# A change to a kernel

A Trainium2 kernel in Tile. Each change is traced through the code before it is run; then its result is given, and at the end why.

## The inputs

From the reference program:

~~~python
D_MODEL = 1024
BATCH = 1
SEQ = 512
DEPTH = 2
GRID_W = 64
CTX_LEN = 256
N_MIXERS = 2
N_MLA = (DEPTH + 1) // 2
N_HYENA = DEPTH // 2
MLA_HEADS = 16
QK_NOPE = 64
QK_ROPE = 32
QK_DIM = QK_NOPE + QK_ROPE
V_HEAD = 64
Q_LORA = 512
KV_LORA = 256
ROPE_THETA = 10000.0
Q_BLOCK = 128
HY_BANDS = 16
HY_POS_DIM = 1 + 2 * HY_BANDS
HY_FILTER_HIDDEN = 64
HY_DECAY_SLOW = math.log(100.0) / 1.5
HY_DECAY_FAST = math.log(100.0) / 0.3
HY_FILTER_INIT = 0.02
D_FF = 2816
EPS = 1e-6
F32 = jnp.float32
DEPTH_2 = 1
SSM_WIDTH = D_MODEL // 2
SSM_GROUP_SIZE = 16
SSM_GROUPS = SSM_WIDTH // SSM_GROUP_SIZE
SSM_STATE = 64
DT_MIN = 1e-3
DT_MAX = 1e-1
POOL_WIDTH = D_MODEL // 2
POOL_WINDOWS = (2, 4, 8, 16)
POOL_GROUPS = len(POOL_WINDOWS)
POOL_GROUP = POOL_WIDTH // POOL_GROUPS
N_IN = 2 * SSM_WIDTH + 2 * POOL_WIDTH + 2 * D_MODEL
_drawn_inputs = setup_inputs
def setup_inputs(seed=0):
    out = dict(first_inputs(seed))
    for name, value in second_inputs(seed + 1).items():
        if name != "x":
            out[name + "_2"] = value
    return out
def setup_inputs(seed=0):
    import zlib
    import numpy as np
    out = dict(_drawn_inputs(seed))
    spreads = {}
    factors = {'mla_g_q': 8.0,
     'hy_b_out': 8.0,
     'ffn_conv_b': 2.734,
     'b_in_2': 7.982,
     'ssm_log_dt_2': 45.384,
     'ssm_lam_re_2': 64.0,
     'ssm_lam_im_2': 38.432,
     'ssm_b_re_2': 54.736,
     'ssm_b_im_2': 58.968,
     'ssm_c_re_2': 56.36,
     'ssm_c_im_2': 55.88,
     'ssm_b_glu_2': 54.767}
    for name, (base, spread) in spreads.items():
        noise = np.random.default_rng([zlib.crc32(name.encode()), seed]).standard_normal(out[name].shape)
        drawn = base * np.exp(spread * noise) if base else spread * noise
        out[name] = jnp.asarray(drawn.astype(out[name].dtype))
    for name, factor in factors.items():
        out[name] = (out[name] * factor).astype(out[name].dtype)
    return out
~~~

## The kernel

This version passes the check below. Parts that the changes do not touch are left out, as marked.

~~~python
import math
from contextlib import ExitStack
import numpy as np
import concourse.bass as bass
import concourse.tile as tile
from concourse import mybir
F32 = mybir.dt.float32
F32R = mybir.dt.float32r
AF = mybir.ActivationFunctionType
ALU = mybir.AluOpType
AX = mybir.AxisListType
PSUM = bass.MemoryType.PSUM
DRAM = bass.MemoryType.DRAM
D = 1024
L = 512
LC = 256
KT = 8
# ... lines 18 to 21 left out
QK_SCALE = 1.0 / math.sqrt(96)
# ... lines 23 to 33 left out
for _n, _w in [
    ("nmix", 16), ("nffn", 16), ("gq", 4), ("gkv", 2), ("hbin", 24), ("hcw", 72), ("hcb", 24),
    ("hbout", 8), ("fcw", 264), ("fcb", 88), ("fing", 8), ("ng2", 8), ("bin2", 32), ("ssmd", 4),
    ("bglu", 4), ("pscale", 4), ("fng2", 8), ("modb", 96),
# ... lines 38 to 40 left out
NVEC = _off
def _cols(v):
    return np.asarray(v).reshape(-1, 128).T
def host_inputs(inp):
    f = lambda n: np.asarray(inp[n])
    out = {}
    out["xT"] = f("x")[0].T.reshape(8, 128, 512)
    out["ctxT"] = f("ctx")[0].T.reshape(8, 128, 256)
    out["c2"] = np.stack([_cols(f("c")[0]), _cols(f("c_ctx"))], axis=2).reshape(128, 16)
    out["crow"] = f("c").reshape(1, 1024)
    vecs = {
        "nmix": _cols(f("norm_mix_g")), "nffn": _cols(f("norm_ffn_g")), "gq": _cols(f("mla_g_q")),
        "gkv": _cols(f("mla_g_kv")), "hbin": _cols(f("hy_b_in")), "hcw": _cols(f("hy_conv_w")),
# ... lines 54 to 56 left out
        "pscale": _cols(f("pool_scale_2")), "fng2": _cols(f("final_norm_g_2")), "modb": _cols(f("mod_b")),
    }
    out["vecs"] = np.concatenate([vecs[n] for n in VEC], axis=1)
    def blocks(w, kt):
        k, n = w.shape
        nm = n // 128
        a = w.reshape(kt, 128, nm, 128).transpose(2, 0, 1, 3).reshape(nm * kt, 128, 128)
# ... lines 64 to 70 stand in the diff
    rot = np.concatenate([np.arange(8, 16), np.arange(0, 8), np.arange(24, 32), np.arange(16, 24)])
    pe = wdkv[:, 256:]
    out["wdkv"] = blocks(np.concatenate([wdkv[:, :256], pe[:, rot], pe[:, rot], pe, pe], axis=1), 8)
    wuq = f("mla_w_uq")[0].reshape(512, 16, 96)
    wuq = np.concatenate([wuq, wuq[:, :, 64:][:, :, rot]], axis=2).reshape(512, 2048)
    out["wuq"] = blocks(wuq, 4)
    out["wuk"] = blocks(f("mla_w_uk")[0], 2)
    out["wuv"] = f("mla_w_uv")[0].reshape(2, 128, 4, 256).transpose(2, 1, 0, 3).reshape(4, 128, 512)
# ... lines 79 to 82 left out
    for l in range(2):
        b = blocks(wup[l], 8).reshape(2, 22, 128, 1024).transpose(1, 0, 2, 3)
        up.append(b.reshape(44, 128, 1024))
        for hf in range(2):
            dn.append(blocks(wdn[l][hf * 1408:(hf + 1) * 1408], 11))
# ... lines 88 to 90 left out
    for q, e in enumerate(((), (0,), (1, 2), (3, 4, 5, 6, 7))):
        order += [16 + 2 * q, 8 + 2 * q, 17 + 2 * q, 9 + 2 * q] + list(e)
    out["hyin"] = blocks(f("hy_w_in")[0], 8)[order]
    out["hyout"] = blocks(f("hy_w_out")[0], 8)
    out["fw1"] = f("hy_f_w1")[0]
    out["fw2"] = f("hy_f_w2")[0]
    out["fw3"] = f("hy_f_w3")[0]
    out["fvec"] = np.stack([f("hy_f_b1")[0], f("hy_f_freq1")[0], f("hy_f_b2")[0], f("hy_f_freq2")[0]], axis=1)
    out["decay"] = f("hy_decay")
    out["dbias"] = f("hy_d_bias")
# ... lines 101 to 115 left out
    def hc(a):
# ... lines 117 to 121 left out
def constants():
# ... lines 123 to 134 left out
    qtab = np.concatenate([np.ones((64, L)), cos, sin], axis=0) * QK_SCALE
    ktab = np.concatenate([sin, sin, cos, cos], axis=0)
# ... lines 137 to 142 left out
    out["zT"] = z.T.astype(np.float32)
    out["negt"] = (-t).reshape(128, 4).astype(np.float32)
# ... lines 145 to 149 left out
    fw = np.stack([c, s, -c, -s], axis=0).transpose(3, 0, 2, 1).reshape(128, 4, 4, 128)
    fw = np.concatenate([fw[:, 0], fw[:, 1], fw[:, 2, 2:], fw[:, 3, 2:]], axis=1).reshape(128, 1536)
    iv = (np.stack([c, s], axis=0) / 512.0).transpose(1, 0, 2, 3).reshape(128, 1024)
    out["fwt"] = fw.astype(np.float32)
    out["ivt"] = iv.astype(np.float32)
    out["ident"] = np.eye(128, dtype=np.float32)
    rc = []
    for win in (2, 4, 8, 16):
        rc.append(1.0 / np.minimum(pos + 1, win))
    out["rcnt"] = np.concatenate(rc).astype(np.float32).reshape(1, 2048)
    return out
def build(nc, tc, A, dbg=None):
    dbg = dbg or {}
    es = ExitStack()
    pe, act, dve = nc.tensor, nc.scalar, nc.vector
    def dump(name, ap):
        if name in dbg:
            nc.sync.dma_start(out=dbg[name], in_=ap)
    const = es.enter_context(tc.tile_pool(name="const", bufs=1))
    wp = es.enter_context(tc.tile_pool(name="wp", bufs=4))
    dram = es.enter_context(tc.tile_pool(name="dram", bufs=1, space=DRAM))
    vecs = const.tile([128, NVEC], F32, name="vecs")
    ident = const.tile([128, 128], F32, name="ident")
    ones = const.tile([128, 128], F32, name="ones")
    epst = const.tile([128, 1], F32, name="epst")
    mods = const.tile([128, 96], F32, name="mods")
# ... lines 176 to 183 stand in the diff
        o = VEC[name][0] + i
        return vecs[:, o:o + n]
    def low(n):
        return tc.high_priority(offset=-n)
    def opool(es_, name, bufs, **kw):
        if "space" not in kw:
            kw["reuse_waits"] = "tile"
        return es_.enter_context(tc.tile_pool(name=name, bufs=bufs, **kw))
    class Stream:
        def __init__(self, src, name, width=1024, ahead=1):
            self.src, self.name, self.blk, self.w, self.ahead = src, name, {}, width, ahead
        def load(self, b):
            if b in self.blk or b >= self.src.shape[0]:
                return
            w = self.w
            raw = wp.tile([128, w], F32, name=f"r_{self.name}_{b}", tag="raw")
            nc.sync.dma_start(out=raw, in_=self.src[b])
            hi = wp.tile([128, w], F32R, name=f"h_{self.name}_{b}", tag="whi")
            lo = wp.tile([128, w], F32R, name=f"l_{self.name}_{b}", tag="wlo")
            act.activation(hi, raw, AF.Copy)
            dve.tensor_tensor(out=lo, in0=raw, in1=hi.bitcast(F32), op=ALU.subtract)
            self.blk[b] = (hi, lo)
        def block(self, b):
            for i in range(self.ahead + 1):
                self.load(b + i)
            return self.blk[b]
        def unit(self, u):
            hi, lo = self.block(u // 8)
            o = (u % 8) * 128
            return hi[:, o:o + 128], lo[:, o:o + 128]
    def split(dsthi, dstlo, src):
        act.activation(dsthi, src, AF.Copy)
        dve.tensor_tensor(out=dstlo, in0=src, in1=dsthi.bitcast(F32), op=ALU.subtract)
    def mm3(ps, w, a, start, stop):
        pe.matmul(ps, w[0], a[0], start=start, stop=False)
        pe.matmul(ps, w[0], a[1], start=False, stop=False)
        pe.matmul(ps, w[1], a[0], start=False, stop=stop)
    def chunk(ps, ws, u0, acts, sl):
        n = len(acts)
        for k in range(n):
            mm3(ps, ws.unit(u0 + k), (acts[k][0][:, sl], acts[k][1][:, sl]), k == 0, k == n - 1)
    FULL = slice(0, L)
    HALVES = (slice(0, 256), slice(256, 512))
    def lead(pss, ws, u0s, acts):
        n = len(acts)
        for sl in HALVES:
            for k in range(n):
                for ps, u0 in zip(pss, u0s):
                    mm3(ps[:, sl], ws.unit(u0 + k), (acts[k][0][:, sl], acts[k][1][:, sl]), k == 0, k == n - 1)
    def stats(pp, tp, tiles, dim):
        w = tiles[0].shape[-1]
        accs = None
        for k, t in enumerate(tiles):
            sq = tp.tile([128, 256], F32, name=f"sq{k}", tag="sq", bufs=2)[:, :w]
            act.activation(sq, t, AF.Square)
            if accs is None:
                accs = sq
            else:
                a2 = tp.tile([128, 256], F32, name=f"sa{k}", tag="sa", bufs=2)[:, :w]
                dve.tensor_tensor(out=a2, in0=accs, in1=sq, op=ALU.add)
                accs = a2
        ps = pp.tile([128, L], F32, name="ps_st", tag="mm")
        pe.matmul(ps[:, :w], ones, accs, start=True, stop=True)
        sd = tp.tile([128, 256], F32, name="sd", tag="sd", bufs=1)[:, :w]
        act.activation(sd, ps[:, :w], AF.Sqrt, bias=epst, scale=1.0 / dim)
        rs = tp.tile([128, 256], F32, name="rs", tag="rs", bufs=3)[:, :w]
        dve.reciprocal(out=rs, in_=sd)
        return rs
    def affine(tp, t, rs, g, sh, hi, lo):
        w = t.shape[-1]
        y = tp.tile([128, 256], F32, name="ny", tag="ny", bufs=4)[:, :w]
        dve.scalar_tensor_tensor(out=y, in0=t, scalar=g, in1=rs, op0=ALU.mult, op1=ALU.mult)
        if sh is None:
            act.activation(hi, y, AF.Copy)
            dve.tensor_tensor(out=lo, in0=y, in1=hi.bitcast(F32), op=ALU.subtract)
        else:
            act.activation(hi, y, AF.Identity, bias=sh)
            dve.scalar_tensor_tensor(out=lo, in0=y, scalar=sh, in1=hi.bitcast(F32), op0=ALU.add, op1=ALU.subtract)
    def pair_tiles(pool, name, n, w=L, tag=None):
        his = [pool.tile([128, w], F32R, name=f"{name}h{k}", tag=tag or f"{name}h{k}") for k in range(n)]
        los = [pool.tile([128, w], F32R, name=f"{name}l{k}", tag=tag or f"{name}l{k}") for k in range(n)]
        return his, los
    def residual_gemm(pp, ws, acts, evac, u_of=lambda m: m * 8, klead=2, nhalf=2, nxt=None, after=None):
# ... lines 267 to 281 left out
        for i, sl in enumerate(HALVES):
            for m in range(KT - nhalf, KT):
                ps = pp.tile([128, L], F32, name="ps_r", tag="mm")
                chunk(ps[:, :256], ws, u_of(m), acts, sl)
                evac(m, sl, ps[:, :256])
            if after is not None:
                after(sl)
    def M(l, part, k=0, n=8):
        o = l * 48 + part * 8 + k
        return mods[:, o:o + n]
    gM0, gC0, gF0, gM1, gF1, gb1 = [moda[:, 8 * i:8 * i + 8] for i in range(6)]
    shc = moda[:, 48:56]
    def gain(dst, sc, g):
        dve.scalar_tensor_tensor(out=dst, in0=sc, scalar=1.0, in1=g, op0=ALU.add, op1=ALU.mult)
    def mod_row(mpool, cb, n):
        raw = mpool.tile([128, 1024], F32, name="mr", tag="mr", bufs=2)
        nc.sync.dma_start(out=raw, in_=A["modT"][n - 16])
        dve.tensor_tensor_reduce(raw, raw, cb, 1.0, 0.0, ALU.mult, ALU.add, mods[:, n:n + 1])
    def mod_bias(n0, n1):
        dve.tensor_tensor(out=mods[:, n0:n1], in0=mods[:, n0:n1], in1=V("modb", n0, n1 - n0), op=ALU.add)
    def load_cb(mpool):
        cb = mpool.tile([128, 1024], F32, name="cb")
        nc.sync.dma_start(out=cb, in_=A["crow"].broadcast_to([128, 1024]))
        act.activation(cb, cb, AF.Silu)
        return cb
    sc2 = const.tile([128, 16], F32, name="sc2")
    act.activation(sc2, c2, AF.Silu)
    es_a = ExitStack()
    rp = opool(es_a, "rp", 1, side="right")
    tp = opool(es_a, "tp0", 2, side="right")
    x0 = [rp.tile([128, L], F32, name=f"x0_{k}") for k in range(KT)]
    cts = [rp.tile([128, LC], F32, name=f"ct{k}") for k in range(KT)]
    def again(k, name):
        return rp.tile([128, L], F32, name=name, tag=f"x0_{k}")
    def againc(k, name):
# ... lines 317 to 330 stand in the diff
            dve.tensor_scalar(out=n, in0=a, scalar1=1.0 / TWO_PI, scalar2=0.25, op0=ALU.mult, op1=ALU.add)
            dve.tensor_scalar(out=n, in0=n, scalar1=MAGIC, scalar2=None, op0=ALU.add)
        else:
            dve.tensor_scalar(out=n, in0=a, scalar1=1.0 / TWO_PI, scalar2=MAGIC, op0=ALU.mult, op1=ALU.add)
        dve.tensor_scalar(out=n, in0=n, scalar1=MAGIC, scalar2=None, op0=ALU.subtract)
        r = tp.tile(shape, F32, name="rsr" + tag, tag="rsr" + tag, bufs=1)
        dve.scalar_tensor_tensor(out=r, in0=n, scalar=-C1, in1=a, op0=ALU.mult, op1=ALU.add)
        dve.scalar_tensor_tensor(out=r, in0=n, scalar=-C2, in1=r, op0=ALU.mult, op1=ALU.add)
        dve.scalar_tensor_tensor(out=r, in0=n, scalar=-C3, in1=r, op0=ALU.mult, op1=ALU.add)
        if quarter:
            dve.tensor_scalar(out=r, in0=r, scalar1=math.pi / 2, scalar2=None, op0=ALU.add)
        dve.tensor_scalar(out=r, in0=r, scalar1=PI32, scalar2=-PI32, op0=ALU.min, op1=ALU.max)
# ... lines 343 to 349 stand in the diff
            pe.matmul(ps[:64], wgt, src, start=True, stop=True)
            a = tp.tile([64, L], F32, name="fa", bufs=1)
            dve.tensor_scalar(out=a, in0=ps[:64], scalar1=fv[:, 2 * i:2 * i + 1], scalar2=fv[:, 2 * i + 1:2 * i + 2],
                              op0=ALU.add, op1=ALU.mult)
# ... lines 354 to 367 stand in the diff
            pe.matmul(ps[0:1], src[:, 0:1], fw3[:, cs], start=True, stop=True)
            dve.tensor_tensor(out=db[:, cs], in0=ps[0:1], in1=db[:, cs], op=ALU.add)
        w3a = hp.tile([64, 1024], F32, name="w3a")
        dve.tensor_tensor(out=w3a, in0=fw3[:, :1024], in1=fw3[:, 1024:], op=ALU.add)
        dve.tensor_tensor(out=fw3[:, :1024], in0=fw3[:, :1024], in1=fw3[:, 1024:], op=ALU.subtract)
        w3 = (w3a, fw3)
# ... lines 374 to 381 stand in the diff
                w = tp.tile([128, W], F32, name="win", bufs=4)
                act.activation(w, dec, AF.Exp, scale=t["nt"][:, r:r + 1])
                win.append(w)
            for ab in range(2):
                th, tl = [], []
                for r in range(4):
                    ps = pp.tile([128, L], F32, name="psh", tag="mm")
                    pe.matmul(ps[:, :W], src[:, r::4], w3[ab][:, cs], start=True, stop=True)
                    a = tp.tile([128, W], F32, name="ta")
                    dve.tensor_tensor(out=a, in0=ps[:, :W], in1=win[r], op=ALU.mult)
                    if r == 0:
                        dve.tensor_copy(a[0:1, :], db[:, cs])
                    h_ = tp.tile([128, W], F32R, name="tah", bufs=5)
                    l_ = tp.tile([128, W], F32R, name="tal", bufs=5)
# ... lines 396 to 401 stand in the diff
                m = ab
                s = 1 - ab
                for q, (ta, tb), ops in (
                    (0, ([(4 * m, 0), (4 * m + 2, 2)], [(4 * m + 1, 1), (4 * m + 3, 3)]), (ALU.add, ALU.subtract)),
                    (2, ([(4 * m, 0), (8 + 2 * m, 2)], [(4 * s + 1, 1), (9 + 2 * s, 3)]),
                     (ALU.add, ALU.subtract) if ab == 0 else (ALU.subtract, ALU.add)),
                ):
                    ps = pp.tile([128, 2, W], F32, name="pac", tag="mm")
                    acc(ps[:, 0], ta)
                    acc(ps[:, 1], tb)
                    sb = tp.tile([128, W], F32, name="sb")
                    act.activation(sb, ps[:, 1], AF.Copy)
                    for e in range(2):
# ... lines 415 to 526 stand in the diff
    ph.close()
    es_a.close()
    es_o = ExitStack()
    op_ = opool(es_o, "op", 1, side="right")
# ... lines 531 to 536 stand in the diff
    wuv = Stream(A["wuv"], "wuv", width=512, ahead=0)
    vt, Qt, Pt, Tt, Ot = {}, {}, {}, {}, {}
    def proj_v(qr, j):
        uvh, uvl = wuv.block(qr)
        ps = pp.tile([128, L], F32, name="psv", tag="pj")
        js = slice(j * 128, (j + 1) * 128)
        for k in range(2):
            w = slice(k * 256, (k + 1) * 256)
            pe.matmul(ps[:, :256], ckh[k][:, js], uvh[:, w], start=(k == 0), stop=False)
            pe.matmul(ps[:, :256], ckl[k][:, js], uvh[:, w], start=False, stop=False)
            pe.matmul(ps[:, :256], ckh[k][:, js], uvl[:, w], start=False, stop=(k == 1))
        v = ap_.tile([128, 4, 2, 64], F32R, name="v", bufs=12)
        p3 = ps[:, :256].rearrange("p (h d) -> p h d", h=4)
        act.activation(v[:, :, 0, :], p3, AF.Copy)
        dve.tensor_tensor(out=v[:, :, 1, :], in0=p3, in1=v[:, :, 0, :].bitcast(F32), op=ALU.subtract)
        vt[qr, j] = v
    def proj_k(h, part):
        cs = (slice(0, L), KC)[part]
        w_ = cs.stop - cs.start
        psk = pp.tile([128, L], F32, name="psk", tag="pj")
        for k in range(2):
            mm3(psk[:, :w_], wuk.unit(h + k), (ckh[k][:, cs], ckl[k][:, cs]), k == 0, k == 1)
        for e in range(2):
            b = (h + e) % 3
            act.activation(Kh[b][0:64, cs], psk[64 * e:64 * e + 64, :w_], AF.Copy)
            dve.tensor_tensor(out=Kl[b][0:64, cs], in0=psk[64 * e:64 * e + 64, :w_],
                              in1=Kh[b][0:64, cs].bitcast(F32), op=ALU.subtract)
    def proj_q(h):
        psq = pp.tile([128, L], F32, name="psq", tag="pj")
        chunk(psq, wuq, h * 4, cq, FULL)
        qf = ap_.tile([128, L], F32, name="qf", bufs=1)
        dve.tensor_tensor(out=qf, in0=psq, in1=qtab, op=ALU.mult)
        Qh = ap_.tile([128, L], F32R, name="Qh")
        Ql = ap_.tile([128, L], F32R, name="Ql")
        split(Qh, Ql, qf)
        Qt[h] = (Qh, Ql)
    def score(h, i):
        kb = h % 3
        Qh, Ql = Qt[h]
        qs = slice(i * 128, (i + 1) * 128)
        pss = pp.tile([128, 1024], F32, name="pss", tag="sc", bufs=2)
        for ks in (slice(0, L), KC):
# ... lines 579 to 581 left out
        nm = ap_.tile([128, 1], F32, name="nm", bufs=4)
        dve.tensor_reduce(out=nm, in_=pss[:, :NK], axis=AX.X, op=ALU.max, negate=True)
        p = ap_.tile([128, NK], F32, name="p", bufs=8)
        sm = ap_.tile([128, 1], F32, name="sm", bufs=4)
# ... lines 586 to 595 stand in the diff
        for i in range(4):
            pe.transpose(pst[:, i * 128:(i + 1) * 128], Pt[h, i][:, j * 128:(j + 1) * 128], ident)
        pth = ap_.tile([128, L], F32R, name="pth", bufs=4)
        ptl = ap_.tile([128, L], F32R, name="ptl", bufs=4)
        split(pth, ptl, pst)
        Tt[h, j] = (pth, ptl)
    def pv_(h, j):
# ... lines 603 to 606 left out
        pe.matmul(Ot[h], vw, pth, start=(j == 0), stop=False)
        pe.matmul(Ot[h], vw, ptl, start=False, stop=(j == 5))
        if j == 5:
            pso = Ot.pop(h)
# ... lines 611 to 625 stand in the diff
        vq = (h + 2) // 4 if (h % 4 >= 2 and h + 2 < H) else None
        steps = [
            (score, n1, (h + 1, 0)), (proj_q, n2, (h + 2,)), (trans, True, (h, 0)),
            (proj_k, kk, (h + 2, 0)), (trans, True, (h, 1)), (pv_, True, (h, 0)),
            (score, n1, (h + 1, 1)), (trans, True, (h, 2)), (pv_, True, (h, 1)), (trans, True, (h, 3)),
            (proj_v, vq is not None, (vq, 3 * (h % 2))), (pv_, True, (h, 2)),
            (score, n1, (h + 1, 2)), (trans, True, (h, 4)), (pv_, True, (h, 3)),
            (proj_k, kk, (h + 2, 1)), (trans, True, (h, 5)),
# ... lines 634 to 642 stand in the diff
    xp = opool(es, "xp", 1)
    xs = [xp.tile([128, L], F32, name=f"x{k}") for k in range(KT)]
    for k in range(KT):
        nc.sync.dma_start(out=xs[k], in_=A["xT"][k])
    H_ = opool(es, "H", 1)
    tp = opool(es, "tp", 2)
    pp = opool(es, "pp", 6, space=PSUM)
    def tmp(name, dt_=F32, shape=(128, L)):
        return tp.tile(list(shape), dt_, name=name, tag="tmp", bufs=8)
    ph = ExitStack()
    hp = opool(ph, "hpo", 1)
# ... lines 654 to 663 stand in the diff
            dve.scalar_tensor_tensor(out=xs[m][:, sl], in0=ps, scalar=g[:, m:m + 1], in1=xs[m][:, sl],
                                     op0=ALU.mult, op1=ALU.add)
        return ev
    def norm_after(g, sh, his, los):
        def after(sl):
            rs = stats(pp, tp, [t[:, sl] for t in xs], D)
            for k in range(KT):
                affine(tp, xs[k][:, sl], rs, g[:, k:k + 1], sh[:, k:k + 1], his[k][:, sl], los[k][:, sl])
        return after
    up = Stream(A["wup"][0], "up0")
    hh, hl = pair_tiles(H_, "h", KT)
    residual_gemm(pp, Stream(A["wo"], "wo"), list(zip(oh, ol)), resid(M(0, 2)), nxt=up,
                  after=norm_after(gF0, M(0, 3), hh, hl))
    dump("x1", xs[3])
    ph.close()
    es_o.close()
    def conv3(ps, o, w0, w1, w2, b):
        act.activation(o, ps, AF.Identity, scale=w1, bias=b)
        dve.scalar_tensor_tensor(out=o[:, 1:L], in0=ps[:, 0:L - 1], scalar=w0, in1=o[:, 1:L], op0=ALU.mult, op1=ALU.add)
        dve.scalar_tensor_tensor(out=o[:, 0:L - 1], in0=ps[:, 1:L], scalar=w2, in1=o[:, 0:L - 1], op0=ALU.mult, op1=ALU.add)
    def ffn(l, ws, hh, hl, after, nxt, bg):
        ph = ExitStack()
        hp = opool(ph, f"hpf{l}", 1)
        gen = bg(ph)
        hx = list(zip(hh, hl))
        def step(n):
            with low(60):
                for _ in range(n):
                    next(gen, None)
        def fcw(tap, ch):
            return V("fcw", l * 132 + tap * 44 + ch)
        first = [None]
        def pair(p):
            if p == 0:
                psa, psg, first[0] = [pp.tile([128, L], F32, name="psl", tag="mm") for _ in range(3)]
                lead([psa, psg, first[0]], ws, [0, 8, 16], hx)
            else:
                if p == 1:
                    psa = first[0]
                else:
                    psa = pp.tile([128, L], F32, name="psa", tag="mm")
                    chunk(psa, ws, p * 16, hx, FULL)
                psg = pp.tile([128, L], F32, name="psg", tag="mm")
                chunk(psg, ws, p * 16 + 8, hx, FULL)
            oa, og = tmp("oa"), tmp("og")
            for ps, o, ch in ((psa, oa, p), (psg, og, 22 + p)):
                conv3(ps, o, fcw(0, ch), fcw(1, ch), fcw(2, ch), V("fcb", l * 44 + ch))
            act.activation(og, og, AF.Silu)
            dve.tensor_tensor(out=oa, in0=oa, in1=og, op=ALU.mult)
            mh = hp.tile([128, L], F32R, name=f"mh{p}", tag="mh", bufs=12)
# ... lines 714 to 720 stand in the diff
            residual_gemm(pp, wd, ms, resid(M(l, 5)), u_of=lambda m: m * 11, **kw)
        ms = [pair(p) for p in range(12)]
        down(0, ms[:11], nhalf=0)
        ms = ms[11:] + [pair(p) for p in range(12, 22)]
        step(1000)
        down(1, ms, nxt=nxt, after=after)
        ph.close()
# ... lines 728 to 735 stand in the diff
        gain(gF1, M(1, 4), V("nffn", 8, 8))
        dve.tensor_tensor(out=gb1, in0=M(1, 2), in1=V("hbout", 0, 8), op=ALU.mult)
        yield
    hyw = Stream(A["hyin"], "hyin")
    h1, l1 = pair_tiles(H_, "h", KT)
    ffn(0, up, hh, hl, norm_after(gM1, M(1, 0), h1, l1), hyw, bg_mods)
    hh, hl = h1, l1
    dump("mods", mods[:, 16:96])
    dump("x2", xs[3])
    up = Stream(A["wup"][1], "up1")
    def hyena(ws, hh, hl, after, nxt):
        ph = ExitStack()
        hp = opool(ph, "hpy", 1)
        x1t = [hp.tile([128, L], F32, name=f"x1_{i}") for i in range(KT)]
        bi = hp.tile([128, 24], F32, name="bi")
        fx = hp.tile([128, 24, 2], F32, name="fx")
        ph2 = ExitStack()
        hp = opool(ph2, "hpy2", 1)
        ft = wp.tile([128, 1024], F32, name="ft2", tag="raw")
        iv = hp.tile([128, 1024], F32, name="iv")
        nc.sync.dma_start(out=ft, in_=A["fwt"][:, :1024])
        nc.sync.dma_start(out=iv, in_=A["ivt"])
        fth = hp.tile([128, 1024], F32R, name="fth2")
        ftl = hp.tile([128, 1024], F32R, name="ftl2")
        split(fth, ftl, ft)
        hcw = lambda t: V("hcw", t * 24, 24)
        dve.tensor_tensor(out=bi, in0=hcw(0), in1=hcw(1), op=ALU.add)
        dve.tensor_tensor(out=bi, in0=bi, in1=hcw(2), op=ALU.add)
        dve.tensor_tensor(out=bi, in0=bi, in1=V("hbin", 0, 24), op=ALU.mult)
        dve.tensor_tensor(out=bi, in0=bi, in1=V("hcb", 0, 24), op=ALU.add)
        dve.tensor_tensor(out=fx[:, :, 0], in0=hcw(0), in1=V("hbin", 0, 24), op=ALU.mult)
        dve.tensor_tensor(out=fx[:, :, 1], in0=hcw(2), in1=V("hbin", 0, 24), op=ALU.mult)
        hx = list(zip(hh, hl))
# ... lines 769 to 771 left out
        W = 256
# ... lines 773 to 775 left out
        def fft(q, vh, vl):
            t256 = lambda name, tag, bufs=1: hp.tile([128, W], F32, name=name, tag=tag, bufs=bufs)
            hf, cs = q // 2, slice((q % 2) * W, (q % 2) * W + W)
# ... lines 779 to 834 left out
                py = pp.tile([128, 4, 128], F32, name="py", tag="bg", bufs=2)
# ... lines 836 to 848 left out
        for q in range(4):
            vh = hp.tile([128, 4, W], F32R, name="vh", bufs=2)
            vl = hp.tile([128, 4, W], F32R, name="vl", bufs=2)
            for i2 in range(2):
                i = 2 * q + i2
                pv = pp.tile([128, L], F32, name="pv", tag="mm")
# ... lines 855 to 870 left out
                cs = slice(i2 * 128, i2 * 128 + 128)
# ... lines 872 to 876 left out
        hp = opool(ph2, "hpy3", 1)
# ... lines 878 to 888 left out
    hh, hl = h1, l1
# ... lines 890 to 901 left out
    def ssm_prep(ph):
        tp = opool(ph, "tps", 1)
        def big(name, shape=(128, 8, 8, 16)):
# ... lines 905 to 924 left out
        range_sin(tp, un, ang, [128, 16], tag="s")
        range_sin(tp, uc, ang, [128, 16], quarter=True, tag="s")
# ... lines 927 to 935 left out
        dve.reciprocal(out=rd, in_=den)
# ... lines 937 to 996 left out
        for _ in range(3):
# ... lines 998 to 1002 left out
        u0, u1 = [big(n, (128, 16, 32)) for n in ("du0", "du1")]
# ... lines 1004 to 1009 left out
        while n < NJ:
# ... lines 1011 to 1015 left out
            sh = [128, 16, n]
# ... lines 1017 to 1029 left out
    def after2(sl):
        acc = []
        for g in (None, 1):
            a = None
            for k in range(KT):
                sq = tp.tile([128, 256], F32, name=f"sq{k}", tag="sq", bufs=2)
# ... lines 1036 to 1038 left out
                else:
                    a2 = tp.tile([128, 256], F32, name=f"sa{k}", tag="sa", bufs=2)
                    dve.tensor_tensor(out=a2, in0=a, in1=sq, op=ALU.add)
                    a = a2
            ps = pp.tile([128, L], F32, name="ps_st", tag="mm")
# ... lines 1044 to 1050 left out
        rs = []
        for v in (v2, v1):
            act.activation(v, v, AF.Sqrt)
            r = tp.tile([128, 256], F32, name="rs", tag="rs", bufs=3)
# ... lines 1055 to 1064 left out
    ph = ExitStack()
    hp = opool(ph, "hp2", 1)
    hh, hl = h1, l1
    hx = list(zip(hh, hl))
# ... lines 1069 to 1073 left out
        ps = pp.tile([128, L], F32, name="psp", tag="mm")
        chunk(ps, ws, pos_[0], hx, FULL)
        pos_[0] += 8
        act.activation(out, ps, func, bias=V("bin2", m))
    p0 = [pp.tile([128, L], F32, name=f"pl{i}", tag="mm") for i in range(2)]
    lead(p0, ws, [0, 8], hx)
    for m in range(4):
# ... lines 1081 to 1086 left out
        act.activation(ua.rearrange("p s j -> p j s"), ps.rearrange("p (j s) -> p j s", s=T), AF.Identity,
                       bias=V("bin2", m))
# ... lines 1089 to 1178 left out
        ps = pp.tile([128, L], F32, name="psp", tag="mm")
# ... lines 1180 to 1219 left out
        ps = pp.tile([128, L], F32, name="psp", tag="mm")
        chunk(ps, wg, m * 4, list(zip(ygh, ygl)), FULL)
        gt = tmp("gt")
        act.activation(gt, ps, AF.Sigmoid, bias=V("bglu", m))
# ... lines 1224 to 1248 left out
    def after3(sl):
        rs = stats(pp, tp, [t[:, sl] for t in xs], D)
# ... lines 1251 to 1271 left out
~~~

## The check

Each version is built for the chip and then run in the instruction-level simulator with its race detector on. The run must end, and the outputs must be finite and agree with the reference within bounds. A version can fail by a data race, a semaphore race, a deadlock, NaN or inf, wrong values, a read of memory that it has not written, or a refusal by the build. The simulator fills memory that was never written with NaN and refuses most reads of bytes that still belong to an earlier tile. Tile gives a tile its slot at its first write; tiles of one tag take their slots in the order in which the code first writes them, while other ready work may be reordered; a deadlock over slots is found when the kernel is built.

## Change 1, to the kernel above

~~~diff
--- before.py
+++ after.py
@@ -64,7 +64,7 @@
         a = a.reshape(nm * kt // 8, 8, 128, 128).transpose(0, 2, 1, 3)
         return a.reshape(nm * kt // 8, 128, 1024)
     mw = f("mod_w")
-    out["mod0"] = mw[0][:, :2048].reshape(8, 128, 2, 1024).transpose(0, 2, 1, 3).reshape(16, 128, 1024)
+    out["mod0"] = mw[0][:, :2048].reshape(8, 128, 2, 2, 512).transpose(3, 0, 1, 2, 4).reshape(16, 128, 1024)
     out["modT"] = np.concatenate([mw[0][:, 2048:].T, mw[1].T], axis=0).reshape(80, 128, 1024)
     out["wdq"] = blocks(f("mla_w_dq")[0], 8)
     wdkv = f("mla_w_dkv")[0]
@@ -176,8 +176,6 @@
     moda = const.tile([128, 64], F32, name="moda")
     c2 = const.tile([128, 16], F32, name="c2")
     nc.sync.dma_start(out=c2, in_=A["c2"])
-    nc.sync.dma_start(out=vecs, in_=A["vecs"])
-    nc.sync.dma_start(out=ident, in_=A["ident"])
     nc.gpsimd.memset(ones, 1.0)
     nc.gpsimd.memset(epst, EPS)
     def V(name, i=0, n=1):
@@ -317,14 +315,12 @@
         return rp.tile([128, LC], F32, name=name, tag=f"ct{k}")
     pp = opool(es_a, "pp0", 5, space=PSUM)
     psm = [pp.tile([2, 512], F32, name=f"psm{i}", tag="mm") for i in range(4)]
-    def hyena_inputs(hp):
-        t = {}
-        for n, sh, src in (("zT", [33, L], "zT"), ("fw1", [33, 64], "fw1"), ("fw2", [64, 64], "fw2"),
-                           ("fv", [64, 4], "fvec"), ("nt", [128, 4], "negt"), ("db", [1, 1024], "dbias"),
-                           ("fw3", [64, 2048], "fw3")):
+    def hyena_inputs(hp, t, n1):
+        for n, sh, src in (("zT", [33, L], A["zT"]), ("fw1", [33, 64], A["fw1"]), ("fw2", [64, 64], A["fw2"]),
+                           ("fv", [64, 4], A["fvec"]), ("fw3", [64, 2048], A["fw3"]), ("nt", [128, 4], A["negt"]),
+                           ("db", [1, 1024], A["dbias"]), ("dec", [128, 1024], A["decay"].broadcast_to([128, 1024])))[len(t):n1]:
             t[n] = hp.tile(sh, F32, name=n)
-            nc.sync.dma_start(out=t[n], in_=A[src])
-        return t
+            nc.sync.dma_start(out=t[n], in_=src)
     def range_sin(tp, out, a, shape, quarter=False, tag=""):
         n = tp.tile(shape, F32, name="rsn" + tag, tag="rsn" + tag, bufs=1)
         if quarter:
@@ -343,7 +339,7 @@
         act.activation(out, r, AF.Sin)
     Hd = dram.tile([2, 8, 128, 512], F32, name="Hd")
     def hyena_filter(hp, tp, pp, t):
-        fw3, fv, db = t["fw3"], t["fv"], t["db"]
+        fv = t["fv"]
         src, wgt = t["zT"], t["fw1"]
         for i in range(2):
             ps = pp.tile([128, L], F32, name="psf", tag="mm")
@@ -354,14 +350,9 @@
             g = hp.tile([64, L], F32, name=f"fg{i}")
             range_sin(tp, g, a, [64, L])
             src, wgt = g, t["fw2"]
-        tabs = []
-        for c0, w in ((0, 1024), (1024, 512)):
-            raw = wp.tile([128, w], F32, name="ftr", tag="raw")
-            nc.sync.dma_start(out=raw, in_=A["fwt"][:, c0:c0 + w])
-            hi = wp.tile([128, w], F32R, name="fth", tag="whi")
-            lo = wp.tile([128, w], F32R, name="ftl", tag="wlo")
-            split(hi, lo, raw)
-            tabs += [(hi[:, o:o + 128], lo[:, o:o + 128]) for o in range(0, w, 128)]
+            yield
+        tabs = t["tabs"]
+        fw3, db = t["fw3"], t["db"]
         for hf in range(2):
             cs = slice(hf * 512, hf * 512 + 512)
             ps = pp.tile([128, L], F32, name="psr", tag="mm")
@@ -374,8 +365,7 @@
         W = 256
         for qd in range(4):
             cs = slice(qd * W, qd * W + W)
-            dec = tp.tile([128, W], F32, name="dec", bufs=2)
-            nc.sync.dma_start(out=dec, in_=A["decay"][:, cs].broadcast_to([128, W]))
+            dec = t["dec"][:, cs]
             act.activation(dec, dec, AF.Abs)
             win = []
             for r in range(4):
@@ -396,6 +386,7 @@
                     split(h_, l_, a)
                     th.append(h_)
                     tl.append(l_)
+                yield
                 def acc(ps, terms):
                     for i, (o, r) in enumerate(terms):
                         mm3(ps, tabs[o], (th[r], tl[r]), i == 0, i == len(terms) - 1)
@@ -415,112 +406,171 @@
                         o = tp.tile([128, W], F32, name="ho", bufs=3)
                         dve.tensor_tensor(out=o, in0=ps[:, 0], in1=sb, op=ops[e])
                         nc.sync.dma_start(out=Hd[qd // 2, 2 * (q + e) + ab][:, (qd % 2) * W:(qd % 2) * W + W], in_=o)
+                    yield
     es_f = ExitStack()
     fhp = opool(es_f, "fhp", 1)
     ftp = opool(es_f, "ftp", 2)
     fpp = opool(es_f, "fpp", 3, space=PSUM)
-    fin_ = hyena_inputs(fhp)
-    for n in range(16):
-        raw = wp.tile([128, 1024], F32, name="rmod", tag="raw")
-        nc.sync.dma_start(out=raw, in_=A["mod0"][n])
-        for i in range(2):
-            pe.matmul(psm[2 * (n % 2) + i], sc2[:, 2 * (n // 2):2 * (n // 2) + 2], raw[:, i * 512:(i + 1) * 512],
-                      start=(n < 2), stop=(n >= 14))
-        if n == 9:
-            for k in range(KT):
-                nc.sync.dma_start(out=x0[k], in_=A["xT"][k])
+    fin_ = {}
+    hyena_inputs(fhp, fin_, 4)
+    nc.sync.dma_start(out=vecs, in_=A["vecs"])
+    nc.sync.dma_start(out=ident, in_=A["ident"])
+    filt = hyena_filter(fhp, ftp, fpp, fin_)
+    mraw = {}
+    def mod_load(n0, n1):
+        for n in range(n0, n1):
+            mraw[n] = wp.tile([128, 1024], F32, name="rmod", tag="raw")
+            nc.sync.dma_start(out=mraw[n], in_=A["mod0"][n])
+    def mod_mm(n0, n1):
+        for n in range(n0, n1):
+            k = n % 8
+            for i in range(2):
+                pe.matmul(psm[2 * (n // 8) + i], sc2[:, 2 * k:2 * k + 2], mraw[n][:, i * 512:(i + 1) * 512],
+                          start=(k == 0), stop=(k == 7))
+    scc = const.tile([128, 16], F32, name="scc")
+    def mod_cols(hf):
+        scr = [tp.tile([128, L], F32, name="scr", tag="zf", bufs=3)[0:2] for _ in range(2)]
+        act.activation(scr[0], psm[2 * hf], AF.Copy)
+        dve.tensor_copy(scr[1], psm[2 * hf + 1])
+        pst = pp.tile([128, 16], F32, name="pst0", tag="mm")
+        for n in range(8):
+            pe.transpose(pst[:, 2 * n:2 * n + 2], scr[n // 4][:, (n % 4) * 128:(n % 4 + 1) * 128], ident[0:2, 0:2])
+        pv = pst.rearrange("p (j n s) -> p j s n", j=2, s=2)
+        o = slice(4 * hf, 4 * hf + 4)
+        for s_, g in ((0, gM0), (1, gC0)):
+            d = scc[:, 8 * s_ + 4 * hf:8 * s_ + 4 * hf + 4]
+            dve.tensor_tensor(out=d, in0=pv[:, 1, s_], in1=V("modb", 8 + 4 * hf, 4), op=ALU.add)
+            gain(g[:, o], d, V("nmix", 4 * hf, 4))
+        for s_, dst in ((0, mods[:, o]), (1, shc[:, o])):
+            dve.tensor_tensor(out=dst, in0=pv[:, 0, s_], in1=V("modb", 4 * hf, 4), op=ALU.add)
+    def square_add(acc, t, first):
+        if first:
+            act.activation(acc, t, AF.Square)
+        else:
+            sq = tp.tile([128, L], F32, name="sqf", tag="sqf")[:, :t.shape[-1]]
+            act.activation(sq, t, AF.Square)
+            dve.tensor_tensor(out=acc, in0=acc, in1=sq, op=ALU.add)
+    def rstd(tiles, dim):
+        w = tiles[0].shape[-1]
+        acc = tp.tile([128, L], F32, name="saf", tag="saf", bufs=1)[:, :w]
+        for k, t in enumerate(tiles):
+            square_add(acc, t, k == 0)
+        return rstd_of(acc, dim)
+    def rstd_of(acc, dim):
+        w = acc.shape[-1]
+        ps = pp.tile([128, L], F32, name="ps_st", tag="mm")
+        pe.matmul(ps[:, :w], ones, acc, start=True, stop=True)
+        rs = tp.tile([128, L], F32, name="rsf", tag="rsf", bufs=1)[:, :w]
+        act.activation(rs, ps[:, :w], AF.Sqrt, bias=epst, scale=1.0 / dim)
+        dve.reciprocal(out=rs, in_=rs)
+        return rs
+    def modulate(t, g, sh, hi, lo):
+        z = tp.tile([128, L], F32, name="zf", tag="zf", bufs=3)[:, :t.shape[-1]]
+        act.activation(z, t, AF.Identity, scale=g, bias=sh)
+        split(hi, lo, z)
+    ph = ExitStack()
+    hp = opool(ph, "hp0", 1, side="right")
+    hh, hl = pair_tiles(hp, "h", KT)
+    ch_, cl_ = pair_tiles(hp, "c", KT, LC)
+    hx = list(zip(hh, hl))
+    hc = list(zip(ch_, cl_))
+    ktab = hp.tile([128, L], F32, name="ktab")
+    mod_load(0, 4)
+    next(filt)
+    hyena_inputs(fhp, fin_, 9)
+    fin_["tabs"] = []
+    for c0, w in ((0, 1024), (1024, 512)):
+        raw = wp.tile([128, w], F32, name="ftr", tag="raw")
+        nc.sync.dma_start(out=raw, in_=A["fwt"][:, c0:c0 + w])
+        hi = fhp.tile([128, w], F32R, name=f"fth{c0}")
+        lo = fhp.tile([128, w], F32R, name=f"ftl{c0}")
+        split(hi, lo, raw)
+        fin_["tabs"] += [(hi[:, o:o + 128], lo[:, o:o + 128]) for o in range(0, w, 128)]
+    for k in range(KT):
+        nc.sync.dma_start(out=x0[k], in_=A["xT"][k])
+    mod_mm(0, 4)
+    mod_load(4, 8)
+    next(filt)
+    mod_mm(4, 8)
+    rs = rstd(x0, D)
+    for k in range(KT):
+        dve.tensor_tensor(out=x0[k], in0=x0[k], in1=rs, op=ALU.mult)
+    mod_cols(0)
+    for k in range(4):
+        modulate(x0[k], gM0[:, k:k + 1], M(0, 0, k, 1), hh[k], hl[k])
     for k in range(KT):
         nc.sync.dma_start(out=cts[k], in_=A["ctxT"][k])
-    pst = pp.tile([128, 32], F32, name="pst0", tag="mm")
-    for j in range(2):
-        scr = rp.tile([128, 1024], F32, name="scr", tag="mr", bufs=2)[0:2]
-        for i in range(2):
-            act.activation(scr[:, i * 512:(i + 1) * 512], psm[2 * j + i], AF.Copy)
-        for n in range(8):
-            pe.transpose(pst[:, 16 * j + 2 * n:16 * j + 2 * n + 2], scr[:, n * 128:(n + 1) * 128], ident[0:2, 0:2])
-    pv = pst.rearrange("p (j n s) -> p j s n", j=2, s=2)
-    scc = const.tile([128, 16], F32, name="scc")
-    for s_, dst in ((0, mods[:, 0:8]), (1, shc)):
-        dve.tensor_tensor(out=dst, in0=pv[:, 0, s_], in1=V("modb", 0, 8), op=ALU.add)
-        dve.tensor_tensor(out=scc[:, 8 * s_:8 * s_ + 8], in0=pv[:, 1, s_], in1=V("modb", 8, 8), op=ALU.add)
-    gain(gM0, scc[:, 0:8], V("nmix", 0, 8))
-    gain(gC0, scc[:, 8:16], V("nmix", 0, 8))
-    rsx = [stats(pp, tp, [t[:, sl] for t in x0], D) for sl in HALVES]
-    rsc = stats(pp, tp, cts, D)
-    with low(1200):
-        hyena_filter(fhp, ftp, fpp, fin_)
+    nc.sync.dma_start(out=ktab, in_=A["ropet"][:, L:])
+    for n in range(8, 16):
+        mod_load(n, n + 1)
+        next(filt)
+        mod_mm(n, n + 1)
+        if n == 11:
+            rs = rstd(cts, D)
+            for k in range(KT):
+                dve.tensor_tensor(out=cts[k], in0=cts[k], in1=rs, op=ALU.mult)
+    wdkv = Stream(A["wdkv"], "wdkv")
+    for b in range(3):
+        wdkv.load(b)
+    mod_cols(1)
+    for k in range(4, 8):
+        modulate(x0[k], gM0[:, k:k + 1], M(0, 0, k, 1), hh[k], hl[k])
+    dump("hx", hh[3].bitcast(F32))
+    for k in range(KT):
+        modulate(cts[k], gC0[:, k:k + 1], shc[:, k:k + 1], ch_[k], cl_[k])
+    psx = [pp.tile([128, L], F32, name="psx", tag="mm") for _ in range(3)]
+    for k in range(KT):
+        for m in range(3):
+            mm3(psx[m], wdkv.unit(m * 8 + k), hx[k], k == 0, k == 7)
+        next(filt, None)
+    for _ in filt:
+        pass
     es_f.close()
     es_mla = ExitStack()
     mp = opool(es_mla, "mp", 1)
-    ph = ExitStack()
-    hp = opool(ph, "hp0", 1, side="right")
     qtab = mp.tile([128, L], F32, name="qtab")
-    ktab = hp.tile([128, L], F32, name="ktab")
     nc.sync.dma_start(out=qtab, in_=A["ropet"][:, :L])
-    nc.sync.dma_start(out=ktab, in_=A["ropet"][:, L:])
-    hh, hl = pair_tiles(hp, "h", KT)
-    ch_, cl_ = pair_tiles(hp, "c", KT, LC)
-    for sl, rs in zip(HALVES, rsx):
-        for k in range(KT):
-            affine(tp, x0[k][:, sl], rs, gM0[:, k:k + 1], M(0, 0, k, 1), hh[k][:, sl], hl[k][:, sl])
-    for k in range(KT):
-        affine(tp, cts[k], rsc, gC0[:, k:k + 1], shc[:, k:k + 1], ch_[k], cl_[k])
-    hx = list(zip(hh, hl))
-    hc = list(zip(ch_, cl_))
-    dump("hx", hh[3].bitcast(F32))
-    wdq = Stream(A["wdq"], "wdq")
-    cqf = [again(i, f"cqf{i}") for i in range(4)]
-    pl = [pp.tile([128, L], F32, name="psq", tag="mm") for _ in range(2)]
-    lead(pl, wdq, [0, 8], hx)
-    for m in range(4):
-        if m < 2:
-            ps = pl[m]
-        else:
-            ps = pp.tile([128, L], F32, name="psq", tag="mm")
-            chunk(ps, wdq, m * 8, hx, FULL)
-        act.activation(cqf[m], ps, AF.Copy)
-    with low(1500):
-        cb = load_cb(rp)
-        for i in range(16, 32):
-            mod_row(rp, cb, i)
-        mod_bias(16, 32)
-    wdkv = Stream(A["wdkv"], "wdkv")
     NK = L + LC
-    ckvf = [(again(4 + i, f"ckx{i}"), againc(i, f"ckc{i}")) for i in range(2)]
+    ckvf = [(again(i, f"ckx{i}"), againc(i, f"ckc{i}")) for i in range(2)]
     Kh = [mp.tile([128, NK], F32R, name=f"Kh{i}") for i in range(3)]
     Kl = [mp.tile([128, NK], F32R, name=f"Kl{i}") for i in range(3)]
     ckh, ckl = pair_tiles(mp, "ck", 2, NK)
     cqh, cql = pair_tiles(mp, "cq", 4)
     KC = slice(L, NK)
+    wdq = Stream(A["wdq"], "wdq")
     for m in range(3):
-        psx = pp.tile([128, L], F32, name="psx", tag="mm")
-        chunk(psx, wdkv, m * 8, hx, FULL)
         psc = pp.tile([128, L], F32, name="psc", tag="mm")
         chunk(psc[:, :LC], wdkv, m * 8, hc, slice(0, LC))
-        if m == 0:
-            for sl in HALVES:
-                rs = stats(pp, tp, [t[:, sl] for t in cqf], 512)
-                for k in range(4):
-                    affine(tp, cqf[k][:, sl], rs, V("gq", k), None, cqh[k][:, sl], cql[k][:, sl])
         if m < 2:
-            act.activation(ckvf[m][0], psx, AF.Copy)
+            act.activation(ckvf[m][0], psx[m], AF.Copy)
             act.activation(ckvf[m][1], psc[:, :LC], AF.Copy)
         else:
-            kpx, kpc = again(6, "kpx"), againc(2, "kpc")
-            u0, u1 = again(7, "u0")[0:64], tp.tile([64, L], F32, name="u1", bufs=1)
-            dve.tensor_tensor(out=u0, in0=psx[0:64, :], in1=ktab[0:64, :], op=ALU.mult)
-            dve.tensor_tensor(out=u1, in0=psx[64:128, :], in1=ktab[64:128, :], op=ALU.mult)
+            kpx, kpc = again(2, "kpx"), againc(2, "kpc")
+            u0, u1 = again(3, "u0")[0:64], again(4, "u1")[0:64]
+            dve.tensor_tensor(out=u0, in0=psx[2][0:64, :], in1=ktab[0:64, :], op=ALU.mult)
+            dve.tensor_tensor(out=u1, in0=psx[2][64:128, :], in1=ktab[64:128, :], op=ALU.mult)
             dve.tensor_tensor(out=kpx[64:128], in0=u0, in1=u1, op=ALU.add)
             act.activation(kpc[64:128], psc[64:128, :LC], AF.Copy)
             for i in range(3):
                 split(Kh[i][64:128, :L], Kl[i][64:128, :L], kpx[64:128])
                 split(Kh[i][64:128, KC], Kl[i][64:128, KC], kpc[64:128])
-        if m == 1:
-            for sl in HALVES + (KC,):
-                src = [ckvf[k][1] if sl is KC else ckvf[k][0][:, sl] for k in range(2)]
-                rs = stats(pp, tp, src, 256)
+    cqa = tp.tile([128, L], F32, name="cqa", tag="zf", bufs=3)
+    for m in range(4):
+        ps = pp.tile([128, L], F32, name="psq", tag="mm")
+        chunk(ps, wdq, m * 8, hx, FULL)
+        act.activation(cqh[m], ps, AF.Copy, scale=V("gq", m))
+        dve.scalar_tensor_tensor(out=cql[m], in0=ps, scalar=V("gq", m), in1=cqh[m].bitcast(F32),
+                                 op0=ALU.mult, op1=ALU.subtract)
+        square_add(cqa, ps, m == 0)
+        if m == 0:
+            for sl, src in ((slice(0, L), [t[0] for t in ckvf]), (KC, [t[1] for t in ckvf])):
+                rs = rstd(src, 256)
                 for k in range(2):
-                    affine(tp, src[k], rs, V("gkv", k), None, ckh[k][:, sl], ckl[k][:, sl])
+                    y = tp.tile([128, L], F32, name="zf", tag="zf", bufs=3)[:, :src[k].shape[-1]]
+                    dve.scalar_tensor_tensor(out=y, in0=src[k], scalar=V("gkv", k), in1=rs, op0=ALU.mult, op1=ALU.mult)
+                    split(ckh[k][:, sl], ckl[k][:, sl], y)
+    rs = rstd_of(cqa, 512)
+    dve.tensor_tensor(out=qtab, in0=qtab, in1=rs, op=ALU.mult)
     cq = list(zip(cqh, cql))
     dump("cq", cqh[1].bitcast(F32))
     dump("ck", ckh[1].bitcast(F32))
@@ -531,6 +581,8 @@
     ph = ExitStack()
     pp = opool(ph, "ppa", 1, space=PSUM)
     ap_ = opool(ph, "ap", 2)
+    rowp = opool(ph, "rowp", 1)
+    cb = load_cb(rowp)
     O = [op_.tile([128, L], F32, name=f"O{k}") for k in range(KT)]
     wuq = Stream(A["wuq"], "wuq")
     wuk = Stream(A["wuk"], "wuk", ahead=0)
@@ -586,10 +638,7 @@
         act.activation(p, pss[:, :NK], AF.Exp, bias=nm, accum_out=sm)
         rsm = ap_.tile([128, 1], F32, name="rsm", bufs=4)
         dve.reciprocal(out=rsm, in_=sm)
-        if i < 3:
-            act.activation(p, p, AF.Copy, scale=rsm)
-        else:
-            dve.tensor_scalar(out=p, in0=p, scalar1=rsm, scalar2=None, op0=ALU.mult)
+        act.activation(p, p, AF.Copy, scale=rsm)
         Pt[h, i] = p
     def trans(h, j):
         pst = pp.tile([128, L], F32, name="pst", tag="tr", bufs=2)
@@ -611,15 +660,19 @@
             ot = ap_.tile([64, L], F32, name="ot", bufs=1)
             act.activation(ot, pso[64:128, :], AF.Copy)
             dve.tensor_tensor(out=O[h // 2][64 * (h % 2):64 * (h % 2) + 64, :], in0=pso[0:64, :], in1=ot, op=ALU.add)
-    proj_q(0)
     proj_k(0, 0)
     proj_k(0, 1)
+    proj_v(0, 0)
+    proj_q(0)
+    proj_v(0, 1)
     proj_q(1)
     for i in range(4):
         score(0, i)
-        proj_v(0, i)
+        if i > 1:
+            proj_v(0, i)
     proj_v(0, 4)
     proj_v(0, 5)
+    nrow = 16
     for h in range(H):
         n1, n2 = h + 1 < H, h + 2 < H
         kk = n2 and h % 2 == 0
@@ -634,9 +687,13 @@
             (proj_v, vq is not None, (vq, 3 * (h % 2) + 1)), (score, n1, (h + 1, 3)), (pv_, True, (h, 4)),
             (proj_v, vq is not None, (vq, 3 * (h % 2) + 2)), (pv_, True, (h, 5)),
         ]
-        for fn, ok, args in steps:
+        for n, (fn, ok, args) in enumerate(steps):
             if ok:
                 fn(*args)
+            if n in (8, 17) and nrow < 40:
+                with low(60):
+                    mod_row(rowp, cb, nrow)
+                nrow += 1
     ph.close()
     es_mla.close()
     dump("O", O[3])
@@ -654,10 +711,7 @@
     oh, ol = pair_tiles(hp, "o", KT)
     for k in range(KT):
         split(oh[k], ol[k], O[k])
-    cb = load_cb(hp)
-    for i in range(32, 48):
-        mod_row(hp, cb, i)
-    mod_bias(32, 48)
+    mod_bias(16, 40)
     gain(gF0, M(0, 4), V("nffn", 0, 8))
     def resid(g):
         def ev(m, sl, ps):
@@ -714,7 +768,7 @@
             ml = hp.tile([128, L], F32R, name=f"ml{p}", tag="ml", bufs=12)
             split(mh, ml, oa)
             if p > 0:
-                step(4)
+                step(4 if p < 14 else 1)
             return mh, ml
         def down(hf, ms, **kw):
             wd = Stream(A["wdn"][l * 2 + hf], f"dn{l}{hf}")
@@ -728,8 +782,10 @@
     def bg_mods(ph):
         mpool = opool(ph, "modb", 1)
         cb = load_cb(mpool)
-        for i in range(48, 96):
+        for i in range(40, 96):
             mod_row(mpool, cb, i)
+            if i == 47:
+                mod_bias(40, 48)
             yield
         mod_bias(48, 96)
         gain(gM1, M(1, 1), V("nmix", 8, 8))
~~~

### Trace

1. The diff, hunk by hunk.
 - Host `mod0`: block order becomes (column half, k), and each row holds 512 shift columns then 512 scale columns.
 - The `vecs` and `ident` loads move later.
 - `hyena_inputs` fills a dict in two slices, and `dec` becomes one [128, 1024] tile.
 - `hyena_filter` becomes a generator. Its tables move from `wp` whi/wlo to `fhp`.
 - The front end uses tag "mm" (5 banks) plus `fpp` (3), with tags "raw", "zf", "sqf", "saf" and "rsf". `hp0` opens earlier.
 - wdkv comes before wdq, and the q norm is folded into `qtab`.
 - Attention gets a `rowp` pool, a reordered prologue, mod rows 16..39 and an ACT-only softmax scale.
 - The post-attention bias becomes `mod_bias(16, 40)`. The background rows become 40..95 with new step counts.

2. `mod0` indices. `reshape(8,128,2,2,512)` gives (k, p, j, half, c), and the transpose gives block n = 8·half + k with row = j·512 + c. `mod_mm` uses `k = n % 8` and `psm[2 * (n // 8) + i]`, so i is j. For n = 0, 7, 8, 15 the flags are start, stop, start, stop. `mod_cols(1)` puts `scr[n // 4]` into columns 2n, and "(j n s)" with j=2, s=2 gives n=4, which makes 16 columns. The bias columns 4..7 (shift) and 12..15 (scale) match. The values agree.

3. Who writes before the first read? `V(...)` and `ident` are first read in `mod_cols(0)`, and both DMAs stand just before `filt = hyena_filter(...)`. `sc2` reads `c2`, whose load stays. `epst` and `ones` are memset first. The first `next(filt)` reads zT, fw1 and fv, and binds fw2. All come from slice [0:4]. The second call of `hyena_inputs` has `len(t)` = 4 and takes fw3, nt, db, dec. `tabs` is added after that, so the length test is not disturbed. `t["tabs"]` is read on the third `next`. Closed.

4. Generator count. There are 2 yields for the sines, then 3 per (qd, ab) over 8 pairs, giving 26. The bare `next(filt)` calls are 1 + 1 + 8 = 10, so none raises StopIteration. Eight more bring it to 18, and `for _ in filt` finishes it before `es_f.close()`. The in-place Abs touches each `dec` quarter once.

5. Raw slots: can `ftr` deadlock? `mod_load(0, 4)` fills all four "raw" slots. The `ftr` DMA is traced before `mod_mm(0, 4)`, the last reader of those slots. Does that matmul need anything from `ftr`? It reads `sc2`, `mraw` and psm only, and the psf matmul traced earlier needs only zT and fw1. The matmuls are therefore ready work and may be issued while `ftr` waits, after which the slots fall free. `mraw[4]` follows `ftr` in tag order, and `ftr` depends only on that release. No cycle.

6. "mm" banks in first-write order: psm0, psm1, ps_st, pst0, psm2, psm3, ps_st, pst0, psx×3, psc. psm2 and psm3 are first written at n = 8, after `mod_cols(0)`. Even if all four psm slots were held, one remains for ps_st and then pst0. Later, psx×3 plus two psc make 5, and psc2 needs psc0, whose reader is `ckvf[0][1]`, traced earlier. `fpp` has its own three banks. Two accumulation groups are never open at once in one bank. Closed.

7. "zf" (3 slots): two `scr`, then modulate tiles, each read at once by `split`. `cqa` is first written at m = 0 and stays live through m = 3. The four `y` tiles rotate in the other two slots. "rsf" has one slot: the x0 multiplies precede the cts rstd, and the `y` operations of the first key norm precede the second. Each release depends on earlier work only.

8. SBUF while `hp0`, `fhp` and `ftp` coexist, in bytes per partition.
 - const: 2752 + 512 + 512 + 32 + 384 + 256 + 3·64 = 4640 for the printed tiles (682 vector columns, as printed).
 - wp: 12·4096 = 49152. rp: 16384 + 8192 = 24576.
 - tp0: 6144 + 4096 + 2048 + 2048 = 14336.
 - hp0: 32768 + 16384 + 2048 = 51200.
 - fhp: 2048 + 256 + 256 + 32 + 8192 + 32 + 4096 + 4096 + 12288 + 4096 + 4096 = 39488.
 - ftp: 2048·3 + 4096 + 2048 + 5120·2 + 2048 + 3072 = 27648.
 Sum 211040, counting printed tiles. The Trainium skill's SBUF page gives about 208 KiB usable after the descriptor scratch. It fits with about 1,800 to spare.

9. SBUF in attention. const 4640, wp 49152, mp 2048 + 18432 + 12288 + 16384 = 49152, op 16384. ap: 24576 + 2048 + 8192 + 24576 + 16384 + 2048 + 384 = 78208. rowp: 8192 + 4096 = 12288. Sum 209824, about 3,000 below about 212,800, counting printed tiles. Lines 579–581 and 603–606 are left out and could add to it, but they existed before. Fits.

10. Pool order. On the right: rp, tp0, hp0, closed as ph then es_a. On the left, es_f closes before mp opens. In PSUM, fpp sits above pp0 and closes first. All nest.

11. wdkv has 384 columns, so 3 blocks. `load(3)` returns. All three stay live in whi/wlo, leaving one slot. The first wdq block is traced after the psc loop and needs only that loop's matmuls. `again(0..4)` reuses x0_0..x0_4 after the `modulate` reads. `u1` moves to x0_4 rows 0:64, with the same partition pattern as before.

12. Is folding the q norm exact? rs depends on the token column only, and is equal in all 128 partitions through `ones`. `proj_q` computes wuqᵀ·cq and multiplies by `qtab` per column, so rs factors out of the contraction. It covers the nope and rope rows alike. `cql` = ps·g − `cqh`, with one PSUM input and a [128, 1] scalar: legal. `square_add` takes the raw `ps`, which is the pre-gain value the norm needs. Scale and bias as [128, 1] operands are what the ScalarE page describes for ACTIVATE. The key norm still multiplies by rs and `gkv` before the split.

13. Attention prologue. `proj_v(0, j)` is called for j = 0, 1, then 2, 3 through `i > 1`, then 4, 5, once each. Weight slots are taken as wuk0, wuv0, wuq0, wuq1, four in all. The next is wuq2 in `proj_q(2)`, after wuq0's last use in `proj_q(1)`. wuk1 comes at head 8, after wuk0's last read at head 6. No cycle.

14. Mod rows. `steps` has 22 entries, so n = 8 and 17 exist, and two rows per head reach 40 after 12 heads. `mod_bias(16, 40)` then serves M(0,2), M(0,3) and M(0,4). Background row 47 is the 8th step and biases 40..47. `down(0)` reads M(0,5) after 11 steps of 4, so after it. The final `mod_bias(48, 96)` does not touch 40..47 again. Total steps 13·4 + 8 = 60 against 57 needed, and `step(1000)` follows.

15. The all-ACT scaling of `p` is the same product on another engine, in place as before. `rsm` is written by DVE, and Tile supplies the wait.

16. Weighing. No step reached a failure. The riskiest points are the SBUF total of step 8, closed by 211040 being below about 212,800, and the `ftr` raw slot, closed because `mod_mm` reads only `sc2` and `mraw[n]`. The forecast is a pass, with the remaining doubt on the tight space and the slot order.

Verdict before the run: it passes the check (chance of passing: 85 in 100).

### Result

The version passed the check.

## Why change 1 passed

A near version deadlocked:

~~~text
DeadlockException: Deadlock detected!
Tile sqf_243 (needed by I-244, InstActivation from kernel.py::456) is waiting for a slot of tag 'sqf' (without tag= or offset=, a tile's tag is its name) of pool 'tp0' (bufs=1); all of that tag's slots are held by sqf_241.
Tile rmod_521 (needed by I-522, InstDMACopy from kernel.py::428) is waiting for a slot of tag 'raw' of pool 'wp' (bufs=4); all of that tag's slots are held by rmod_328, rmod_391, rmod_416, rmod_441.
If the tiles on a line above must be live at the same time, raise bufs= for their tag or give some of them another tag.
  line 1330, in kernel: with tile.TileContext(nc) as tc:
~~~

From that version to this one (the hunks that bear on the fault; 3 others are left out):

~~~diff
--- before.py
+++ after.py
@@ -449,15 +444,16 @@
         for s_, dst in ((0, mods[:, o]), (1, shc[:, o])):
             dve.tensor_tensor(out=dst, in0=pv[:, 0, s_], in1=V("modb", 4 * hf, 4), op=ALU.add)
+    def square_add(acc, t, first):
+        if first:
+            act.activation(acc, t, AF.Square)
+        else:
+            sq = tp.tile([128, L], F32, name="sqf", tag="sqf")[:, :t.shape[-1]]
+            act.activation(sq, t, AF.Square)
+            dve.tensor_tensor(out=acc, in0=acc, in1=sq, op=ALU.add)
     def rstd(tiles, dim):
         w = tiles[0].shape[-1]
-        acc = None
-        for t in tiles:
-            sq = tp.tile([128, L], F32, name="sqf", tag="sqf", bufs=1)[:, :w]
-            act.activation(sq, t, AF.Square)
-            if acc is not None:
-                a2 = tp.tile([128, L], F32, name="saf", tag="saf")[:, :w]
-                dve.tensor_tensor(out=a2, in0=acc, in1=sq, op=ALU.add)
-                sq = a2
-            acc = sq
+        acc = tp.tile([128, L], F32, name="saf", tag="saf", bufs=1)[:, :w]
+        for k, t in enumerate(tiles):
+            square_add(acc, t, k == 0)
         return rstd_of(acc, dim)
     def rstd_of(acc, dim):
@@ -556,5 +555,5 @@
                 split(Kh[i][64:128, :L], Kl[i][64:128, :L], kpx[64:128])
                 split(Kh[i][64:128, KC], Kl[i][64:128, KC], kpc[64:128])
-    acc = None
+    cqa = tp.tile([128, L], F32, name="cqa", tag="zf", bufs=3)
     for m in range(4):
         ps = pp.tile([128, L], F32, name="psq", tag="mm")
@@ -563,11 +562,5 @@
         dve.scalar_tensor_tensor(out=cql[m], in0=ps, scalar=V("gq", m), in1=cqh[m].bitcast(F32),
                                  op0=ALU.mult, op1=ALU.subtract)
-        sq = tp.tile([128, L], F32, name="sqf", tag="sqf", bufs=1)
-        act.activation(sq, ps, AF.Square)
-        if m:
-            a2 = tp.tile([128, L], F32, name="saf", tag="saf")
-            dve.tensor_tensor(out=a2, in0=acc, in1=sq, op=ALU.add)
-            sq = a2
-        acc = sq
+        square_add(cqa, ps, m == 0)
         if m == 0:
             for sl, src in ((slice(0, L), [t[0] for t in ckvf]), (KC, [t[1] for t in ckvf])):
~~~

The easiest place to break was the new sum of squares. The near version wrote every square to `tag="sqf", bufs=1` and kept the first as `acc`. The only reader that frees it is the add of the second square, and that square needs the same single slot. The message says so: `sqf_243` waits for a slot held by `sqf_241` of pool `tp0`. Its second line shows `rmod_521` waiting for four held "raw" slots. That is likely a consequence, since those matmuls write psm2 and psm3, whose first writes stand behind that of ps_st, which reads the stuck sum, in the "mm" order of step 6; the message does not link the lines.

The version that passed writes the first square straight into `saf`, through `act.activation(acc, t, AF.Square)`. Later squares go to `sqf` and are added in place by `dve.tensor_tensor(out=acc, in0=acc, in1=sq, op=ALU.add)`. Each `sqf` tile is then freed by its own add, so no square is held for the next one. The call also drops `bufs=1`, so the tag now has the two slots of pool `tp0`. For the q norm the sum is `cqa`, in a "zf" slot. The near `for m in range(4)` loop carried `acc = sq` on the same one-slot tag; that fault was not run, as the build stopped at the first.

The deciding rule comes from the message and the stated slot rule: a tile that stays live until its successor is used cannot share a one-slot tag with it.

On a chip. No chip run of this version is shown, and a pass in the simulator leaves that open.

The trace in hindsight. The forecast was right. The real risk was only partly closed: step 7 checks "zf" and "rsf", and step 8 counts `sqf` and `saf` as bytes, but no step asks what frees a square. Step 16 names the space total and the `ftr` slot as riskiest, not the accumulator.

Step 11 is false in "The first wdq block" and "needs only that loop's matmuls": wdkv fills three of four whi/wlo slots, so wdq block 0 takes the fourth; block 1 is the first that waits. Step 6 is too narrow in "psc2 needs psc0": `psx[0]` is freed by its copy into `ckvf[0][0]`, traced earlier still, so either bank serves. The other numbers recount: 26 yields, 211040 and 209824 bytes for the printed tiles, 22 steps, 60 against 57.

The pass settles the builder's doubts on space and slots. Step 9 rested in part on left-out lines.

To carry over. When a running sum over tiles is rewritten, find the instruction that frees each tile and check that it does not need another tile of the same tag beyond `bufs`. Check this apart from the byte total.
